# Adaptive-norm block: gated linear attention, Fourier mixing, gated convolutional feed-forward

A Trainium2 kernel in Tile, and a series of changes to it. Each change is traced through the code, then its result is given.

The kernel handles nine tiles of 128 tokens in three groups of three. Each fp32 operand of `mm3` is split into an F32R high part, usually on ScalarE, and a low part on VectorE or GpSimd, and `mm3` multiplies a pair with three TensorE matmuls into one PSUM accumulator. `zmm` streams the input projection while `ORDER` interleaves the steps of three `gla` generators, one per token tile. Intermediate results go through DRAM tiles to `final`, `dft`, `out_mm` and then `ffn`, whose 22 steps run `up` one step ahead of `down`. Dependencies between accesses to the same tile order the engines, and each tag's slot count bounds how many of its tiles are alive at once.

## The inputs

The reference program's inputs, by name, type and shape:

~~~text
x_prompt: float32 [1, 128, 1024]
x_sample: float32 [1, 1024, 1024]
state_gla: float32 [1, 1, 2, 4, 64, 128]
c: float32 [1, 1024]
c_ctx: float32 [1024]
g_pre_mix: float32 [1, 1024]
g_post_mix: float32 [1, 1024]
g_pre_ffn: float32 [1, 1024]
g_post_ffn: float32 [1, 1024]
w_ada: float32 [1, 1024, 6144]
b_ada: float32 [1, 6144]
w_in: float32 [1, 1024, 2080]
w_gate_f: float32 [1, 16, 256]
b_gate_f: float32 [1, 256]
w_gate_b: float32 [1, 16, 256]
b_gate_b: float32 [1, 256]
g_gla: float32 [1, 128]
w_out: float32 [1, 1024, 1024]
w_up: float32 [1, 1024, 5632]
conv_w: float32 [1, 3, 5632]
conv_b: float32 [1, 5632]
w_down: float32 [1, 2816, 1024]
~~~

## The kernel

This version passes the check below. Parts that the changes do not touch are left out, as marked.

~~~python
import math
from collections import deque
from contextlib import ExitStack
import numpy as np
import concourse.bass as bass
import concourse.mybir as mybir
import concourse.tile as tile
F32 = mybir.dt.float32
F32R = mybir.dt.float32r
BF16 = mybir.dt.bfloat16
I32 = mybir.dt.int32
AF = mybir.ActivationFunctionType
ALU = mybir.AluOpType
PSUM = bass.MemoryType.PSUM
DRAM = bass.MemoryType.DRAM
P = 128
D = 1024
KT = D // P
NT = 9
NG = 3
GT = 3
GN = GT * P
HEADS = 4
DFF = 2816
NK = DFF // P
EPS = 1e-6
IN_COLS = 2080
C_F, C_Q, C_K, C_V, C_A, C_G = 0, 512, 768, 1024, 1536, 1568
NV = C_G - C_V
ROWS_A = 68
WR, WB, HB, DB, UB = 6, 5, 10, 3, 3
ZSHARE, ASHARE = 4, 2
_ = None
ORDER = [3, _, _, 0, _, _, _, _, 0, 0, 1, 1, 0, 1, 2, 2, 0, 0, 2, 1, 1, 1, 2, 2, 2]
ORDER_END = 16
CW_ROWS = 88
YK, GK = 3, 5
XI, LI, FN = 7, 4, 8
class Background:
    def __init__(self):
        self.queue = deque()
    def add(self, gen):
        self.queue.append(gen)
    def tick(self, n=1):
        while n > 0 and self.queue:
            try:
                next(self.queue[0])
                n -= 1
            except StopIteration:
                self.queue.popleft()
    def drain(self):
        while self.queue:
            self.tick()
def steps(nk, ni, tail=2):
    tail = min(tail, nk)
    for k in range(nk - tail):
        for i in range(ni):
            yield k, i
    for i in range(ni):
        for k in range(nk - tail, nk):
            yield k, i
class K:
    def __init__(self, tc, io, outs):
        self.tc = tc
        self.nc = tc.nc
        self.io = io
        self.outs = outs
        self.st = tc.nc.scalar
        self.nw = 0
        self.bg = Background()
        self.slow = Background()
    def hi(self, out, src, eng="a"):
        nc = self.nc
        if eng == "a":
            nc.scalar.copy(out, src)
        elif eng == "p":
            nc.gpsimd.tensor_scalar(out, src, 1.0, 0.0, op0=ALU.mult, op1=ALU.add)
        else:
            nc.vector.tensor_copy(out, src)
    def lo(self, out, src, hi, eng="v"):
        e = self.nc.vector if eng == "v" else self.nc.gpsimd
        e.tensor_tensor(out=out, in0=src, in1=hi.bitcast(F32), op=ALU.subtract)
    def wsplit(self, wh, wl, w, share):
        self.nw += 1
        self.split(wh, wl, w, el="p" if self.nw % share == 0 else "v")
    def split(self, out_hi, out_lo, src, eh="a", el="v"):
        self.hi(out_hi, src, eh)
        self.lo(out_lo, src, out_hi, el)
    def mm3(self, out, ah, al, bh, bl, first, last):
        mm = self.nc.tensor.matmul
        mm(out, ah, bh, start=first, stop=False)
        mm(out, ah, bl, start=False, stop=False)
        mm(out, al, bh, start=False, stop=last)
    def rstd(self, pool, ss, n, scale):
        nc = self.nc
        r = pool.tile([P, n], F32, tag="rstd", name="rstd", bufs=4)
        nc.vector.tensor_scalar(r, ss, scale, EPS, op0=ALU.mult, op1=ALU.add)
        nc.gpsimd.tensor_tensor(out=r, in0=r, in1=self.neghalf[:, :n], op=ALU.pow)
        return r
    def run(self):
        tc, nc, io = self.tc, self.nc, self.io
        pool = lambda es, name, **kw: es.enter_context(tc.tile_pool(name=name, reuse_waits="tile", **{"bufs": 1, **kw}))
        with ExitStack() as es:
            self.c = c = pool(es, "const")
            self.hx = pool(es, "hx")
            self.dr = pool(es, "dram", space=DRAM)
            dram = lambda n, w: [self.dr.tile([P, w], F32, name=f"{n}{t}") for t in range(NT)]
            self.d_x1 = dram("dx1_", D)
            self.d_gz, self.d_o, self.d_q = (dram(n, 512) for n in ("dgz", "do", "dq"))
            self.d_zf = self.dr.tile([P, NT, 512], F32, name="dzf")
            self.d_g = self.dr.tile([4, D], F32, name="dgates")
            self.constants()
            self.d_y = self.dr.tile([P, HEADS, NT * P], F32, name="dy")
# ... lines 114 to 120 left out
            def swap():
                ega.close()
                self.dc = pool(edc, "dftc")
            self.swap = swap
            with ExitStack() as e1:
                self.zw = pool(e1, "zw", side="right")
                self.pz = pool(e1, "psz", bufs=4, space=PSUM)
                self.ada_setup()
                self.gla_setup()
                first = self.ada_first()
                next(first)
                self.slow.add(self.ada_rest())
                self.zmm(0, first)
                for g in range(1, NG):
                    self.zmm(g)
                self.slow.drain()
            self.bg.drain()
            with ExitStack() as e2:
                self.dp = pool(e2, "dft", side="right")
                self.pd = pool(e2, "psd", bufs=4, space=PSUM)
                self.pu, self.utag = self.pm, "m"
                for t in (8, 7, 6):
                    self.bg.add(self.final(t, self.gb))
                self.dft()
                self.bg.drain()
# ... lines 146 to 173 left out
    def constants(self):
        nc, c, io = self.nc, self.c, self.io
        self.rc = c.tile([16, P], F32, name="rc")
        self.ra = c.tile([49, P], F32, name="ra")
# ... lines 178 to 181 left out
        self.ident = c.tile([P, P], F32, name="ident")
        nc.sync.dma_start(self.ident, io["k_ident"])
        self.late = [(self.ra[0:16, :], ba[0:16]), (self.ra[16:32, :], ba[24:40]),
                     (self.ra[32:40, :], rows(io["g_pre_mix"])), (self.ra[40:48, :], rows(io["g_pre_ffn"])),
                     (self.ra[48:49, :], io["g_gla"])]
        self.neghalf = c.tile([P, 4], F32, name="neghalf")
        nc.gpsimd.memset(self.neghalf, -0.5)
        self.cw = c.tile([P, 4, 44], F32, name="cw")
        self.cols = c.tile([P, 49], F32, name="cols")
        self.AB = c.tile([P, 2, 2, 2, KT], F32, name="AB")
    def gla_setup(self):
        nc, io, ga, gb, mid = self.nc, self.io, self.ga, self.gb, self.mid
        self.d0 = ga.tile([P, HEADS, P + 1], F32, name="d0")
        nc.vector.memset(self.d0, 1.0)
        nc.vector.memset(self.d0[:, :, 0:1], 0.0)
        self.maskf = gb.tile([P, P], I32, name="maskf")
        self.dbl = gb.tile([P, P], F32, name="dbl")
        self.qd = [gb.tile([P, HEADS, 2, P], F32R, name=f"q{n}") for n in "hl"]
        for q in self.qd:
            nc.gpsimd.memset(q.bitcast(F32), 0.0)
        self.sgn = ga.tile([P, 2], F32, name="sgn")
        nc.gpsimd.memset(self.sgn[0:64, 0:1], 1.0 / 16)
        nc.gpsimd.memset(self.sgn[0:64, 1:2], -1.0 / 16)
        nc.gpsimd.memset(self.sgn[64:128, 0:1], -1.0 / 16)
        nc.gpsimd.memset(self.sgn[64:128, 1:2], 1.0 / 16)
        self.ones = ga.tile([P, 1], F32, name="ones")
        nc.gpsimd.memset(self.ones, 1.0)
        self.zh = ga.tile([P, GN], F32R, name="zh")
        self.zl = ga.tile([P, GN], F32R, name="zl")
        nc.gpsimd.memset(self.zh.bitcast(F32)[0:64], 0.0)
        nc.gpsimd.memset(self.zh.bitcast(F32)[0:1], 1.0)
        nc.gpsimd.memset(self.zl.bitcast(F32)[0:64], 0.0)
        self.sk = [mid.tile([P, HEADS, P], F32, name=f"sk{t}") for t in range(1, NT)]
        self.sk.insert(0, None)
        self.fac = [mid.tile([P, 3, HEADS], F32, name=f"fac{t}") for t in range(NT)]
        self.wg = ga.tile([P, HEADS, P], F32, tag="E", name="wg")
        nc.gpsimd.memset(self.wg, 0.0)
    def gla_loads(self):
        nc, io, ga, wg = self.nc, self.io, self.ga, self.wg
        for o, s in ((0, "f"), (1, "b")):
            hs = slice(64 * o, 64 * o + 64)
            for base in (64, 96):
                nc.sync.dma_start(wg[base + 16 * o:base + 16 + 16 * o, :, hs],
                                  io["w_gate_" + s].rearrange("o r (h d) -> (o r) h d", d=64))
            nc.sync.dma_start(wg[0:1, :, hs], io["b_gate_" + s].rearrange("o (h d) -> o h d", d=64))
        self.wgh = ga.tile([P, HEADS, P], F32R, name="wgh")
        self.wgl = ga.tile([P, HEADS, P], F32R, name="wgl")
        self.split(self.wgh, self.wgl, wg)
        nc.sync.dma_start(self.maskf, io["k_mask"])
        nc.sync.dma_start(self.dbl, io["k_dbl"])
        nc.sync.dma_start(self.sk[1][0:64], io["k_state"][0:64])
        nc.sync.dma_start(self.sk[NT - 1][64:128], io["k_state"][64:128])
    def wtile(self, n=512, first=False):
        zw = self.zw
        if first:
            tag = ("kt", "kh", "vh", "kl", "ah", "vl", "al", "wr")[self.nw % 8]
            bufs = WR if tag == "wr" else 3 if tag[0] == "v" else 2
            w = (zw if tag == "wr" else self.gb).tile([P, n], F32, tag=tag, name="wr", bufs=bufs)
        else:
            w = zw.tile([P, n], F32, tag="wr", name="wr", bufs=WR)
        wh = zw.tile([P, n + 32 if n > 512 else n], F32R, tag="wh", name="wh", bufs=WB)
        wl = zw.tile([P, 512], F32R, tag="wl", name="wl", bufs=WB)
        return w, wh, wl
    def ada_setup(self):
        nc, c, io, zw = self.nc, self.c, self.io, self.zw
        self.load_pc(zw)
        ps = self.pm.tile([P, 512], F32, tag="m", name="ps_c")
        nc.tensor.transpose(ps[:, :16], self.rc, self.ident[:16, :16])
        sc = zw.tile([P, 2, KT], F32, name="sc")
        nc.scalar.activation(sc, ps[:, :16].rearrange("p (s k) -> p s k", s=2), AF.Silu)
        self.sil = st = zw.tile([P, 4 * KT + P], F32R, name="st")
        nc.gpsimd.memset(st.bitcast(F32), 0.0)
        for s in range(2):
            nc.scalar.copy(st[:, s:4 * KT:4], sc[:, s, :])
        for s in range(2):
            nc.vector.tensor_tensor(out=st[:, 2 + s:4 * KT:4], in0=sc[:, s, :],
                                    in1=st[:, s:4 * KT:4].bitcast(F32), op=ALU.subtract)
        self.sel = zw.tile([4, 2], F32, name="sel")
        nc.scalar.dma_start(self.sel, io["k_sel"])
    def ada_half(self, col, res):
# ... lines 262 to 264 left out
        acc = (self.pz if early else self.pm).tile([P, 512], F32, tag="z" if early else "m", name="ada")
# ... lines 266 to 273 left out
        r = zw.tile([4, 512], F32, tag="adar", name="adar", bufs=1)
        nc.scalar.copy(r, acc[0:4, :])
        res.append(r)
    def modulate(self, which, base, n, bcol, gcol):
        nc = self.nc
        ks = slice(4 * n, 4 * n + 4)
        for what in (1, 0):
            res = []
            yield from self.ada_half(base + what * D + n * 512, res)
            pp = self.pm.tile([P, 512], F32, tag="m", name="ps_col")
# ... lines 284 to 294 left out
    def gate(self, i, p):
        nc, io, zw = self.nc, self.io, self.zw
        for n in range(2):
# ... lines 298 to 300 left out
            gq, gb = (zw.tile([2, 512], F32, tag=n, name=n, bufs=1) for n in ("gq", "gb"))
            nc.sync.dma_start(gq, io["g_post_ffn" if i else "g_post_mix"][:, o:o + 512].to_broadcast([2, 512]))
            nc.sync.dma_start(gb, io["b_ada"][:, p * D + o:p * D + o + 512].to_broadcast([2, 512]))
            pp = self.pm.tile([P, 512], F32, tag="m", name="ps_g")
# ... lines 305 to 309 left out
    def ada_first(self):
        nc = self.nc
        for n in range(2):
            for i, _ in enumerate(self.modulate(0, 0, n, 0, 32)):
# ... lines 314 to 316 left out
                if n == 0 and i == LI:
                    for dst, src in self.late:
                        nc.sync.dma_start(dst, src)
                    ps = self.pm.tile([P, 512], F32, tag="m", name="ps_c")
# ... lines 321 to 327 left out
    def ada_rest(self):
        nc, io = self.nc, self.io
        cwr = io["conv_w"].rearrange("o j (k p) -> (o j k) p", p=P)
        cr = [self.zw.tile([CW_ROWS, P], F32, tag="stg", name=f"cr{i}", bufs=2) for i in range(2)]
# ... lines 332 to 334 left out
        for i in range(2):
            ps = self.pm.tile([P, 512], F32, tag="m", name="ps_cw")
# ... lines 337 to 343 left out
    def load_gates(self, i, pool):
        nc = self.nc
        self.G = []
        for s in range(2):
            g = pool.tile([P, D], F32, name=f"G{s}")
            nc.sync.dma_start(g, self.d_g[2 * i + s:2 * i + s + 1, :].to_broadcast([P, D]))
            self.G.append(g)
    def normalise(self, x):
        nc = self.nc
        junk = self.hx.tile([P, D], BF16, tag="junk", name="junk", bufs=1)
        ss = self.hx.tile([P, 1], F32, tag="ss", name="ss", bufs=4)
        nc.scalar.activation(junk, x, AF.Square, accum_out=ss)
        return self.rstd(self.hx, ss, 1, 1.0 / D)
    def to_h(self, xs, g, which, pool, tag, k, hp):
        nc = self.nc
        pp = pool.tile([P, 512], F32, tag=tag, name="ps_x")
# ... lines 360 to 362 left out
        hk = hp.tile([P, GN], F32R, tag="hh", name="hh", bufs=nb)
        lk = hp.tile([P, GN], F32R, tag="hl", name="hl", bufs=nb)
        raw = self.hx.tile([P, GN], F32, tag="hraw", name="hraw", bufs=2)
        A = self.AB[:, which, 0]
        B = self.AB[:, which, 1]
# ... lines 368 to 372 left out
    def load_pc(self, pool):
        self.pc = pool.tile([P, 512], F32, name="pc")
        self.nc.sync.dma_start(self.pc, self.io["k_pc"])
    def xtile(self, t, pool, x):
# ... lines 377 to 382 left out
        if t < 3 and pool is self.zw:
            pr = self.gb.tile([P, 512], F32, tag=("at", "kv")[i], name="pr", bufs=1)
        else:
            pr = pool.tile([P, 512], F32, tag="pr", name="pr", bufs=1)
# ... lines 387 to 391 left out
    def xload(self, g):
        nc = self.nc
        self.xs = xs = []
        for t in range(3 * g, 3 * g + 3):
            x = self.hx.tile([P, D], F32, tag="x", name="x", bufs=3)
            self.xtile(t, self.zw, x)
            r = self.normalise(x)
            nc.vector.tensor_scalar(x, x, r, None, op0=ALU.mult)
            xs.append(x)
    def xprep(self, g):
        self.hnext = []
        for k in range(KT):
            self.hnext.append(self.to_h(self.xs, g, 0, self.pm, "m", k, self.hx))
            yield
    def zmm(self, g, first=None):
        nc, io, zw, ga, gb = self.nc, self.io, self.zw, self.ga, self.gb
        w_in = io["w_in"][0]
        self.h = h = self.hnext
        def weights(col, n):
            cache = {}
            def get(k):
                if k not in cache:
                    w, wh, wl = self.wtile(n)
                    nc.sync.dma_start(w, w_in[k * P:(k + 1) * P, col:col + n])
                    if n > 512:
                        self.hi(wh[:, :n], w)
                        self.lo(wl, w[:, :512], wh[:, :512])
                        self.lo(wh[:, n:], w[:, 512:], wh[:, 512:n])
                    else:
                        self.wsplit(wh, wl, w, ZSHARE)
                    cache[k] = (wh, wl)
                    return cache[k], True
                return cache[k], False
            return get
        def tick(new):
            if new:
                self.bg.tick()
                self.slow.tick()
        acc = [self.pz.tile([P, 512], F32, tag="z", name="zv") for _ in range(4)]
        get = weights(C_V, NV)
        v = [None] * 3
        for k, i in steps(KT, 4):
# ... lines 434 to 455 left out
            else:
                vh = gb.tile([P, 512], F32R, tag="vh", name="vh", bufs=3)
                vl = gb.tile([P, 512], F32R, tag="vl", name="vl", bufs=3)
# ... lines 459 to 463 left out
        def run(order):
            for i in order:
                if callable(i):
                    i()
                elif i is not None:
                    next(gl[i])
                yield
# ... lines 471 to 475 left out
        acc = [self.pz.tile([P, GN], F32, tag="z", name="zqk") for _ in range(4)]
        get = weights(C_Q, 512)
        for k, i in steps(KT, 4):
# ... lines 479 to 482 left out
            if k == KT - 1:
                if i == 0:
                    qk += [ga.tile([P, HEADS, GN], F32, tag=f"qk{j}", name=f"qk{j}") for j in range(2)]
# ... lines 486 to 496 left out
        for name, col in (("f", C_F), ("g", C_G)):
# ... lines 498 to 500 left out
            acc = [self.pz.tile([P, 512], F32, tag="z", name="zt") for _ in range(3)]
            get = weights(col, 512)
            for k, i in steps(KT, 3):
# ... lines 504 to 512 left out
                if name == "g":
                    st = zw.tile([P, 512], F32, tag="stg", name="stg", bufs=2)
                    nc.scalar.activation(st, acc[i], AF.Silu)
                    self.st.dma_start(self.d_gz[t], st)
                else:
                    st = zw.tile([P, 512], F32, tag="stg", name="stf", bufs=2)
                    nc.scalar.copy(st, acc[i])
                    self.st.dma_start(self.d_zf[:, t, :], st)
    def decays(self):
        nc = self.nc
        self.u = u = self.ga.tile([P, 3, HEADS, P + 1], F32, tag="u", name="u")
# ... lines 524 to 526 left out
        y = self.ga.tile([P, 3, HEADS, P], F32, tag="qk1", name="y")
        for h in range(HEADS):
            py = self.pm.tile([P, GN], F32, tag="m", name="ps_y")
# ... lines 530 to 536 left out
    def gla(self, t, dec, qk, v):
# ... lines 538 to 541 left out
        def tmp(tag, dt=F32, bufs=2):
            gp = self.ga if tag in ("E", "ep") else self.gb
            return gp.tile(H3, dt, tag=tag, name=tag, bufs=bufs)
        def bc(col, rows=slice(0, P)):
            n = rows.stop - rows.start
            return col[rows, :, None].to_broadcast([n, HEADS, P])
        fl = lambda a: a.rearrange("p h d -> p (h d)")
        cs = self.ga.tile([P, HEADS, P + 1], F32, tag="cs", name="cs", bufs=1)
# ... lines 550 to 553 left out
        E = tmp("E", bufs=1)
        nc.vector.tensor_tensor(out=E[f], in0=cs[f, :, 1:], in1=bc(Rf, f), op=ALU.subtract)
        nc.vector.tensor_tensor(out=E[b], in0=cs[b, :, 0:P], in1=bc(Rb, b), op=ALU.subtract)
        ep = tmp("ep", bufs=1)
        nc.scalar.activation(ep, E, AF.Exp, scale=self.sgn[:, 0:1])
        nc.scalar.activation(E, E, AF.Exp, scale=self.sgn[:, 1:2])
        fac = self.fac[t]
        nc.vector.tensor_copy(fac[f, 0, :], Rf[f])
        nc.vector.tensor_copy(fac[b, 1, :], Rb[b])
        nc.vector.tensor_tensor(out=fac[f, 1, :], in0=T[f], in1=Rf[f], op=ALU.subtract)
        nc.vector.tensor_tensor(out=fac[b, 0, :], in0=T[b], in1=Rb[b], op=ALU.subtract)
        nc.vector.tensor_copy(fac[:, 2, :], T)
        nc.scalar.activation(fac, fac, AF.Exp, scale=1.0 / 16)
        yield
        q = ep
        nc.gpsimd.tensor_tensor(out=q, in0=qk[0][:, :, ts], in1=ep, op=ALU.mult)
        kt = tmp("kt")
        nc.vector.tensor_tensor(out=kt, in0=qk[1][:, :, ts], in1=E, op=ALU.mult)
        qh, ql = self.qd
        kh, kl = (tmp(n, F32R) for n in ("kh", "kl"))
        for d, r in enumerate((f, b)):
            self.split(qh[r, :, d, :], ql[r, :, d, :], q[r])
        self.split(kh, kl, kt)
        if t > 0:
            self.st.dma_start(self.d_q[t], fl(q))
        yield
        at = tmp("at", bufs=1)
        for h in range(0, HEADS, 2):
            ps = self.pm.tile([P, 2, 2, P], F32, tag="m", name="ps_a")
            for j in range(2):
                self.mm3(ps[:, j], kh[:, h + j, :], kl[:, h + j, :], qh[:, h + j], ql[:, h + j], True, True)
            nc.scalar.copy(at[:, h:h + 2, :], ps[:, :, 1, :])
            nc.vector.copy_predicated(at[:, h:h + 2, :], self.maskf[:, None, :].to_broadcast([P, 2, P]), ps[:, :, 0, :])
        nc.gpsimd.tensor_tensor(out=at, in0=at, in1=self.dbl[:, None, :].to_broadcast(H3), op=ALU.mult)
        ah, al = tmp("ah", F32R), tmp("al", F32R)
        self.split(ah, al, at)
        yield
        vh, vl = v[i]
        po = self.pm.tile(H3, F32, tag="m", name="ps_o")
        for h in range(HEADS):
            s = slice(h * P, (h + 1) * P)
            self.mm3(po[:, h, :], ah[:, h, :], al[:, h, :], vh[:, s], vl[:, s], True, True)
        if t < NT - 3:
            o, kv = tmp("at", bufs=1), tmp("kv", bufs=1)
        else:
            x = self.hx.tile([P, D], F32, tag="x", name="ox", bufs=3).rearrange("p (j h d) -> p j h d", j=2, h=HEADS)
            o, kv = x[:, 0], x[:, 1]
        nc.scalar.copy(o, po)
        self.st.dma_start(self.d_o[t], fl(o))
        yield
        pk = self.pm.tile(H3, F32, tag="m", name="ps_k")
        for h in range(HEADS):
            nc.tensor.transpose(pk[:, h, :], kt[:, h, :], self.ident)
        kth, ktl = tmp("kth", F32R, 1), tmp("ktl", F32R, 1)
        self.split(kth, ktl, pk)
        yield
        pv = self.pm.tile(H3, F32, tag="m", name="ps_v")
        for h in range(HEADS):
            s = slice(h * P, (h + 1) * P)
            self.mm3(pv[:, h, :], kth[:, h, :], ktl[:, h, :], vh[:, s], vl[:, s], True, True)
        nc.vector.tensor_tensor(out=kv, in0=pv, in1=bc(fac[:, 1, :]), op=ALU.mult)
        if t == 0:
            self.st.dma_start(self.outs[2], kv)
        else:
            sk = self.sk
            if t > 1:
                nc.scalar.copy(sk[t - 1][b], kv[b])
            if t < NT - 1:
                nc.gpsimd.tensor_tensor(out=sk[t + 1][f], in0=sk[t][f], in1=bc(fac[:, 2, :], f), op=ALU.mult)
                nc.gpsimd.tensor_tensor(out=sk[t + 1][f], in0=sk[t + 1][f], in1=kv[f], op=ALU.add)
        yield
    def states(self, t, s):
        nc = self.nc
        b = slice(64, 128)
        bc = lambda col, r: col[r, :, None].to_broadcast([r.stop - r.start, HEADS, P])
        sk, fac = self.sk, self.fac[t]
        if t > 1:
            nc.gpsimd.tensor_tensor(out=s[b], in0=sk[t][b], in1=bc(fac[:, 2, :], b), op=ALU.mult)
            nc.gpsimd.tensor_tensor(out=sk[t - 1][b], in0=s[b], in1=sk[t - 1][b], op=ALU.add)
        nc.gpsimd.tensor_tensor(out=s, in0=sk[t], in1=bc(fac[:, 0, :], slice(0, P)), op=ALU.mult)
    def dft_constants(self):
        nc, io, dc = self.nc, self.io, self.dc
        def const(src, shape, name):
            raw = self.zw.tile(shape, F32, tag="wr", name=name + "r", bufs=WR)
            nc.sync.dma_start(raw, src)
            h = dc.tile(shape, F32R, name=name + "h")
            l = dc.tile(shape, F32R, name=name + "l")
            self.split(h, l, raw)
            return h, l
        self.ce, self.co = [], []
        self.csp = const(io["k_csp"], [P, P], "csp")
        yield
        self.cd = const(io["k_cd"], [P, 2, P], "cd")
        yield
        for lst, src, n, m in ((self.ce, "k_cse", "ce", 2), (self.co, "k_cso", "co", 4)):
            for t in range(m):
                lst.append(const(io[src][t], [P, 512], f"{n}{t}"))
                yield
    def dft(self):
        nc, io, dp = self.nc, self.io, self.dp
        H3 = [P, HEADS, P]
        def psum(shape):
            return self.pd.tile(shape, F32, tag="d", name="ps_d")
        csp, cd, ce, co = self.csp, self.cd, self.ce, self.co
        def tmp(tag, dt=F32R, bufs=2):
            return dp.tile(H3, dt, tag=tag, name=tag, bufs=bufs)
        def load(h):
            z = dp.tile([P, 8, P], F32, tag="zs", name="zs", bufs=2)
            nc.sync.dma_start(z, self.d_zf[:, 1:, h * P:(h + 1) * P])
            return z
# ... lines 664 to 677 left out
        qs = dp.tile([P, HEADS, 64], F32, tag="qs", name="qsp", bufs=2)
        nc.scalar.copy(qs, pq)
        yp = dp.tile(H3, F32, tag="ys", name="yp", bufs=2)
# ... lines 681 to 685 left out
        def second(h, odd, ah, al, y):
# ... lines 687 to 694 left out
            qs = dp.tile([P, 256], F32, tag="qs", name="qs", bufs=2)
# ... lines 696 to 705 left out
        for h in range(HEADS):
# ... lines 707 to 709 left out
            y = dp.tile([P, 1024], F32, tag="ys", name="ys", bufs=2)
            for odd in range(2):
# ... lines 712 to 723 left out
                ah = dp.tile([P, 512], F32R, tag="abh", name="abh", bufs=2)
                al = dp.tile([P, 512], F32R, tag="abl", name="abl", bufs=2)
# ... lines 726 to 729 left out
                else:
                    for p in range(2):
                        for t in range(2):
                            self.mm3(pa[:, p * 256:p * 256 + 256], eh[:, 2 * p + t, :], el[:, 2 * p + t, :],
                                     *(a[:, t * 256:t * 256 + 256] for a in m[p]), t == 0, t == 1)
                    pick = lambda a: a.rearrange("p (c two) -> p two c", two=2)
                    self.split(pick(ah), pick(al), pa.rearrange("p (two c) -> p two c", two=2))
                if pend is not None:
                    second(*pend)
                if h > 0:
                    self.bg.tick(2)
                pend = (h, odd, ah, al, y)
        second(*pend)
    def final(self, t, op):
        nc = self.nc
        H3 = [P, HEADS, P]
        fl = lambda a: a.rearrange("p h d -> p (h d)")
        names = {} if op is not self.gb else dict(
            gz="kh", fo="kl", fq="at", sh="ah", sl="al", fqh="kth", fql="ktl", sq="kv", st="st")
        def tmp(tag, dt=F32, bufs=2):
            tag = names.get(tag, tag)
            if names:
                bufs = 1 if tag in ("at", "kth", "ktl", "kv", "st") else 2
            return op.tile(H3, dt, tag=tag, name=tag, bufs=bufs)
        i = t % 3
        if i == 2:
            self.mxn = [[self.hx.tile([P, GN], F32R, tag=n, name=n, bufs=HB) for _ in range(HEADS)]
                        for n in ("hh", "hl")]
        mx = self.mxn
        gz, o = tmp("gz"), tmp("fo")
        nc.sync.dma_start(fl(gz), self.d_gz[t])
        nc.sync.dma_start(fl(o), self.d_o[t])
        if t > 0:
            st = tmp("st", bufs=1)
            self.states(t, st)
            q = tmp("fq")
            nc.sync.dma_start(fl(q), self.d_q[t])
            sh, sl, qh, ql = (tmp(n, F32R, 1) for n in ("sh", "sl", "fqh", "fql"))
            self.split(sh, sl, st)
            self.split(qh, ql, q)
            yield
            ps = self.pu.tile(H3, F32, tag=self.utag, name="ps_i")
            for h in range(HEADS):
                self.mm3(ps[:, h, :], qh[:, h, :], ql[:, h, :], sh[:, h, :], sl[:, h, :], True, True)
            nc.vector.tensor_tensor(out=o, in0=ps, in1=o, op=ALU.add)
        sq = tmp("sq", BF16, 1)
        ss = self.hx.tile([P, HEADS], F32, tag="ss4", name="ss4", bufs=3)
        for h in range(HEADS):
            nc.scalar.activation(sq[:, h, :], o[:, h, :], AF.Square, accum_out=ss[:, h:h + 1])
        r = self.rstd(self.hx, ss, HEADS, 1.0 / P)
        for h in range(HEADS):
            nc.vector.scalar_tensor_tensor(gz[:, h, :], o[:, h, :], r[:, h:h + 1], gz[:, h, :],
                                           op0=ALU.mult, op1=ALU.mult)
        yield
        pt = self.pu.tile(H3, F32, tag=self.utag, name="ps_t")
        for h in range(HEADS):
            nc.tensor.transpose(pt[:, h, :], gz[:, h, :], self.ident)
        s = slice(i * P, (i + 1) * P)
        for h in range(HEADS):
            gain = self.cols[:, 48:49]
            nc.scalar.activation(mx[0][h][:, s], pt[:, h, :], AF.Copy, scale=gain)
            nc.vector.scalar_tensor_tensor(mx[1][h][:, s], pt[:, h, :], gain, mx[0][h][:, s].bitcast(F32),
                                           op0=ALU.mult, op1=ALU.subtract)
        yield
    def wide(self, src, cache, k):
        nc, wd = self.nc, self.wd
        new = k not in cache
        if new:
            w = wd.tile([P, D], F32, tag="dr", name="dr", bufs=2)
            nc.sync.dma_start(w, src[k * P:(k + 1) * P, :])
            wh = wd.tile([P, D], F32R, tag="dh", name="dh", bufs=DB)
            wl = wd.tile([P, D], F32R, tag="dl", name="dl", bufs=DB)
            self.split(wh, wl, w)
            cache[k] = (wh, wl)
        return cache[k], new
    def out_mm(self, g):
        nc, io, op = self.nc, self.io, self.oa
        mx = self.mxn
        acc = [self.pa.tile([P, 2, 512], F32, tag="acc", name="acc") for _ in range(3)]
        yh, yl = (op.tile([P, HEADS, GN], F32R, tag=f"y{j}", name=f"y{j}", bufs=1) for j in range(2))
        order = [4, 5, 6, 7, 0, 1, 2, 3]
        for k, i in steps(KT, 3):
            kk = order[k]
            if kk not in self.wout:
                w = self.wo.tile([P, D], F32, tag="or", name="or", bufs=2)
                nc.sync.dma_start(w, io["w_out"][0, kk * P:(kk + 1) * P, :])
                self.wout[kk] = [self.wo.tile([P, D], F32R, name=f"o{n}{kk}") for n in "hl"]
                self.split(*self.wout[kk], w)
            wh, wl = self.wout[kk]
            if k == YK and i == 0:
                for h in range(HEADS):
                    yr = op.tile([P, GN], F32, tag="yr", name="yr", bufs=2)
# ... lines 822 to 836 left out
            if k == KT - 1:
                t = 3 * g + i
                hx = g == 2 or g == 1 and i == 0
                x = (self.hx if hx else op).tile([P, D], F32, tag="x", name="xr", bufs=3 if hx else 2)
                self.xtile(t, op, x)
                self.post(op, acc[i], x, self.G[0 if t == 0 else 1], self.d_x1[t])
        self.bg.drain()
    def post(self, pool, acc, x, G, dst, add="p", st=None):
        st = st or self.st
        nc = self.nc
        fa = acc.rearrange("p n c -> p (n c)")
        r = self.normalise(fa)
        y = pool.tile([P, D], F32, tag="yo", name="yo", bufs=1)
        nc.vector.scalar_tensor_tensor(y, fa, r, G, op0=ALU.mult, op1=ALU.mult)
        (nc.gpsimd if add == "p" else nc.vector).tensor_tensor(out=x, in0=y, in1=x, op=ALU.add)
        st.dma_start(dst, x)
    def norm2(self, g):
        nc = self.nc
        xs = []
        for t in range(3 * g, 3 * g + 3):
            x = self.hx.tile([P, D], F32, tag="x", name="x", bufs=3)
            self.tc.keep_in_program_order(nc.sync.dma_start(x, self.d_x1[t]))
            r = self.normalise(x)
            nc.vector.tensor_scalar(x, x, r, None, op0=ALU.mult)
            xs.append(x)
            yield
        self.hnext = []
        hp = self.fp if g == 1 else self.hx
        for k in range(KT):
            self.hnext.append(self.to_h(xs, g, 1, self.pu, "u", k, hp))
            yield
    def ffn(self, g):
        nc, io, fp = self.nc, self.io, self.fp
        w_up, w_down = io["w_up"][0], io["w_down"][0]
        h = self.hnext
        acc = [self.pa.tile([P, 2, 512], F32, tag="acc", name="acc") for _ in range(3)]
        def up(kk, raws, j):
            res = []
            for half in range(2):
                idx = half * NK + kk
                wh = self.fu.tile([P, KT, P], F32R, tag="uh", name="uh", bufs=UB)
                wl = self.fu.tile([P, KT, P], F32R, tag="ul", name="ul", bufs=UB)
                self.split(wh, wl, raws[half][:, :, j * P:(j + 1) * P], eh="a" if half else "p")
                pu = self.pu.tile([P, GN], F32, tag="u", name="ps_u")
                for k in range(KT):
                    self.mm3(pu, wh[:, k, :], wl[:, k, :], *h[k], k == 0, k == KT - 1)
                t1 = fp.tile([P, GN], F32, tag=f"t{half}", name=f"t{half}", bufs=2)
                cwc = lambda n: self.cw[:, n, idx:idx + 1]
                nc.scalar.activation(t1, pu, AF.Identity, bias=cwc(3), scale=cwc(1))
                pv = pu.rearrange("p (s c) -> p s c", c=64)
                tv = t1.rearrange("p (s c) -> p s c", c=64)
                for n, dst, src in ((0, slice(1, 64), slice(0, 63)), (2, slice(0, 63), slice(1, 64))):
                    nc.vector.scalar_tensor_tensor(tv[:, :, dst], pv[:, :, src], cwc(n), tv[:, :, dst],
                                                   op0=ALU.mult, op1=ALU.add)
                if g == 0:
                    nc.vector.scalar_tensor_tensor(t1[:, 64:65], pu[:, 63:64], cwc(0), t1[:, 64:65],
                                                   op0=ALU.mult, op1=ALU.add)
                    nc.vector.scalar_tensor_tensor(t1[:, 63:64], pu[:, 64:65], cwc(2), t1[:, 63:64],
                                                   op0=ALU.mult, op1=ALU.add)
                res.append(t1)
            val, gate = res
            nc.scalar.activation(gate, gate, AF.Silu)
            a = fp.tile([P, GN], F32, tag="a", name="a", bufs=2)
            nc.vector.tensor_tensor(out=a, in0=val, in1=gate, op=ALU.mult)
            ah = fp.tile([P, GN], F32R, tag="ah", name="ah", bufs=4)
            al = fp.tile([P, GN], F32R, tag="al", name="al", bufs=4)
            self.split(ah, al, a)
            return ah, al
        cache = {}
        acts = {}
        def down(kk, i):
            (wh, wl), _ = self.wide(w_down, cache, kk)
            ah, al = acts[kk]
            s = slice(i * P, (i + 1) * P)
            for n in range(2):
                ns = slice(n * 512, n * 512 + 512)
                self.mm3(acc[i][:, n, :], ah[:, s], al[:, s], wh[:, ns], wl[:, ns], kk == 0, kk == NK - 1)
        for kk in range(NK):
            j = kk % 2
            if j == 0:
                raws = []
                for half in range(2):
                    raw = self.fr.tile([P, KT, 2 * P], F32, tag=f"ur{half}", name=f"ur{half}", bufs=2)
                    o = half * DFF + kk * P
                    nc.sync.dma_start(raw, w_up[:, o:o + 2 * P].rearrange("(k p) c -> p k c", p=P))
                    raws.append(raw)
            acts[kk] = up(kk, raws, j)
            if g == 2 and kk == 1:
                self.load_gates(1, fp)
            if 0 < kk < NK - 1:
                for i in range(3):
                    down(kk - 1, i)
            if kk == 8 and g:
                self.bg.add(self.norm2(g - 1))
            if kk >= 8:
                self.bg.tick()
        self.bg.drain()
        for i in range(3):
            t = 3 * g + i
            x = fp.tile([P, D], F32, tag="x1", name="x1", bufs=3)
            nc.sync.dma_start(x, self.d_x1[t])
            down(NK - 2, i)
            down(NK - 1, i)
            dst = self.outs[0] if t == 0 else self.outs[1][(t - 1) * P:t * P, :]
            self.post(fp, acc[i], x, self.G[0 if t == 0 else 1], dst, "v" if g == 0 else "p",
                      nc.sync if g == 0 else None)
def _constants():
    f = np.float32
    quarter = D // 4
    omega = (f(1.0) / (f(10000.0) ** (np.arange(quarter, dtype=f) / f(quarter)))).astype(f)
    emb = lambda n: (lambda a: np.concatenate([np.sin(a), np.cos(a)], axis=-1).astype(f))(
        np.arange(n, dtype=f)[:, None] * omega)
    pr, pc = emb(16), emb(64)
    j, i = np.arange(P)[:, None], np.arange(P)[None, :]
    n = np.arange(512, dtype=np.int64)[:, None]
    w = lambda prod, m: 2 * np.pi * (prod % m) / m
    s = 1.0 / math.sqrt(1024 * P)
    ke, n4 = np.arange(512), np.arange(256, dtype=np.int64)[:, None]
    k4 = np.arange(256)
    a4 = [2 * np.where(k4 <= 128, k4, k4 - 128), 2 * (k4 % 128) + 1]
# ... lines 957 to 977 left out
def kernel(**inputs):
# ... lines 979 to 982 left out
    def give(name, a):
        a = np.ascontiguousarray(a)
        arrays[f"in_{name}_dram"] = a
        io[name] = nc.dram_tensor(f"in_{name}_dram", a.shape, mybir.dt.from_np(a.dtype), kind="ExternalInput").ap()
# ... lines 987 to 995 left out
    outs = [nc.dram_tensor(f"out_{i}_dram", s, F32, kind="ExternalOutput").ap() for i, s in enumerate(shapes)]
# ... lines 997 to 1003 left out
~~~

## The check

Each version is built for the chip and then run in the instruction-level simulator with its race detector on. The run must end, and the outputs must be finite and agree with the reference within bounds. A version can fail by a data race (a PSUM bank conflict among them), a semaphore race, a deadlock, NaN or inf, wrong values, a read of memory that it has not written, or a refusal by the build. The simulator fills memory that was never written with NaN and refuses most reads of bytes that still belong to an earlier tile. Tile gives a tile its slot at its first write; tiles of one tag take their slots in the order in which the code first writes them, while other ready work may be reordered; a deadlock over slots is found when the kernel is built.

## Change 1, to the kernel above

This one passes the check and is taken as given; a later change starts from it.

~~~diff
--- before.py
+++ after.py
@@ -745,11 +745,11 @@
         H3 = [P, HEADS, P]
         fl = lambda a: a.rearrange("p h d -> p (h d)")
         names = {} if op is not self.gb else dict(
-            gz="kh", fo="kl", fq="at", sh="ah", sl="al", fqh="kth", fql="ktl", sq="kv", st="st")
+            gz="kh", fo="kl", fq="at", sh="ah", sl="al", fqh="kth", fql="ktl", sq="kv")
         def tmp(tag, dt=F32, bufs=2):
             tag = names.get(tag, tag)
             if names:
-                bufs = 1 if tag in ("at", "kth", "ktl", "kv", "st") else 2
+                bufs = 1 if tag in ("at", "kth", "ktl", "kv") else 2
             return op.tile(H3, dt, tag=tag, name=tag, bufs=bufs)
         i = t % 3
         if i == 2:
~~~

## Change 2, to the kernel above

~~~diff
--- before.py
+++ after.py
@@ -36,6 +36,7 @@
 CW_ROWS = 88
 YK, GK = 3, 5
 XI, LI, FN = 7, 4, 8
+LAST = 3
 class Background:
     def __init__(self):
         self.queue = deque()
@@ -86,9 +87,11 @@
     def split(self, out_hi, out_lo, src, eh="a", el="v"):
         self.hi(out_hi, src, eh)
         self.lo(out_lo, src, out_hi, el)
-    def mm3(self, out, ah, al, bh, bl, first, last):
+    def mm3(self, out, ah, al, bh, bl, first, last, pin=False):
         mm = self.nc.tensor.matmul
-        mm(out, ah, bh, start=first, stop=False)
+        m = mm(out, ah, bh, start=first, stop=False)
+        if pin:
+            self.tc.keep_in_program_order(m)
         mm(out, ah, bl, start=False, stop=False)
         mm(out, al, bh, start=False, stop=last)
     def rstd(self, pool, ss, n, scale):
@@ -850,6 +853,23 @@
         nc.vector.scalar_tensor_tensor(y, fa, r, G, op0=ALU.mult, op1=ALU.mult)
         (nc.gpsimd if add == "p" else nc.vector).tensor_tensor(out=x, in0=y, in1=x, op=ALU.add)
         st.dma_start(dst, x)
+    def post_halves(self, pool, acc, x, G, dst):
+        nc = self.nc
+        junk = self.hx.tile([P, D], BF16, tag="junk", name="junk", bufs=1)
+        ss = self.hx.tile([P, 2], F32, name="ssh")
+        r = self.hx.tile([P, 1], F32, tag="rstd", name="rstd", bufs=4)
+        y = pool.tile([P, D], F32, tag="yo", name="yo", bufs=1)
+        half = [slice(0, 512), slice(512, D)]
+        for n in range(2):
+            nc.scalar.activation(junk[:, half[n]], acc[:, n, :], AF.Square, accum_out=ss[:, n:n + 1])
+        nc.vector.tensor_scalar(r, ss[:, 0:1], 1.0 / D, EPS, op0=ALU.mult, op1=ALU.add)
+        nc.vector.scalar_tensor_tensor(r, ss[:, 1:2], 1.0 / D, r, op0=ALU.mult, op1=ALU.add)
+        nc.gpsimd.tensor_tensor(out=r, in0=r, in1=self.neghalf[:, :1], op=ALU.pow)
+        for n, st in enumerate((nc.scalar, nc.sync)):
+            c = half[n]
+            nc.vector.scalar_tensor_tensor(y[:, c], acc[:, n, :], r, G[:, c], op0=ALU.mult, op1=ALU.mult)
+            (nc.vector if n else nc.gpsimd).tensor_tensor(out=x[:, c], in0=y[:, c], in1=x[:, c], op=ALU.add)
+            st.dma_start(dst[:, c], x[:, c])
     def norm2(self, g):
         nc = self.nc
         xs = []
@@ -904,13 +924,13 @@
             return ah, al
         cache = {}
         acts = {}
-        def down(kk, i):
+        def down(kk, i, pin=False, ns=range(2)):
             (wh, wl), _ = self.wide(w_down, cache, kk)
             ah, al = acts[kk]
             s = slice(i * P, (i + 1) * P)
-            for n in range(2):
-                ns = slice(n * 512, n * 512 + 512)
-                self.mm3(acc[i][:, n, :], ah[:, s], al[:, s], wh[:, ns], wl[:, ns], kk == 0, kk == NK - 1)
+            for n in ns:
+                cs = slice(n * 512, n * 512 + 512)
+                self.mm3(acc[i][:, n, :], ah[:, s], al[:, s], wh[:, cs], wl[:, cs], kk == 0, kk == NK - 1, pin)
         for kk in range(NK):
             j = kk % 2
             if j == 0:
@@ -923,7 +943,7 @@
             acts[kk] = up(kk, raws, j)
             if g == 2 and kk == 1:
                 self.load_gates(1, fp)
-            if 0 < kk < NK - 1:
+            if 0 < kk < NK - LAST + 1:
                 for i in range(3):
                     down(kk - 1, i)
             if kk == 8 and g:
@@ -931,6 +951,9 @@
             if kk >= 8:
                 self.bg.tick()
         self.bg.drain()
+        for kk in range(NK - LAST, NK - 1):
+            for i in range(2):
+                down(kk, i, g == 0)
         for i in range(3):
             t = 3 * g + i
             x = fp.tile([P, D], F32, tag="x1", name="x1", bufs=3)
~~~

This sets `LAST = 3`, adds pinning to `mm3` and `down`, defines `post_halves`, and issues some late `down` calls before the `x1` loop. Two things are to be checked: whether the main loop, the added loop and the `x1` loop together give each `acc[i]` every `kk` exactly once, and whether the three `dh` and `dl` slots and four `ah` and `al` slots cover the delayed products.

`NK` is 22 and `LAST` is 3. The main loop's `0 < kk < NK - LAST + 1` admits `kk` 1 to 19, so `down(kk - 1, i)` covers steps 0 to 18 on all three accumulators. The added loop runs `range(19, 21)` for `i` 0 and 1, giving them 19 and 20. The `x1` loop still holds `down(NK - 2, i)` and `down(NK - 1, i)`, which are 20 and 21 for every `i`.

So `acc[0]` and `acc[1]` receive step 20 twice, and `acc[2]` never receives step 19. `start` is set only at `kk == 0`, so the second 20 adds to the sum and nothing clears it. The loops are the same for every `g`, so all nine token tiles are wrong: tile 0 in `self.outs[0]`, the other eight in `self.outs[1]`. `self.outs[2]` is stored by `gla` and does not pass here.

The slots do suffice. Steps 19, 20 and 21 fill the three `dh` and `dl` slots and need three of the four `ah` and `al` slots. The build therefore finishes, every access is ordered, and only the sums are wrong.

Verdict: it gives wrong values.

Result: the version gave wrong values.

~~~text
output 0 (1, 128, 1024): relative error 1.456e-01 (under 2e-2 is asked for); farthest at (0, 108, 182): 47.708370208740234 for 3.5481035709381104
output 1 (1, 1024, 1024): relative error 1.677e-01 (under 2e-2 is asked for); farthest at (0, 627, 240): 12.608659744262695 for -45.73721694946289
output 2 (1, 1, 2, 4, 64, 128): relative error 5.709e-06 (under 2e-2 is asked for); farthest at (0, 0, 1, 0, 27, 51): -336.9255676269531 for -336.9289855957031
~~~

## Change 3, to the kernel above

~~~diff
--- before.py
+++ after.py
@@ -31,8 +31,8 @@
 WR, WB, HB, DB, UB = 6, 5, 10, 3, 3
 ZSHARE, ASHARE = 4, 2
 _ = None
-ORDER = [3, _, _, 0, _, _, _, _, 0, 0, 1, 1, 0, 1, 2, 2, 0, 0, 2, 1, 1, 1, 2, 2, 2]
-ORDER_END = 16
+ORDER = [3, _, _, 0, _, _, _, _, 0, 1, 1, _, 2, 2, 0, 1, 0, 0, 2, 1, 0, 1, 2, 1, 2, 2]
+ORDER_END = 14
 CW_ROWS = 88
 YK, GK = 3, 5
 XI, LI, FN = 7, 4, 8
~~~

This changes the interleaving of the three `gla` generators in `ORDER` and lowers `ORDER_END` from 16 to 14. Two things are to be checked: whether the two-buffer tags `kt`, `kh` and `kl` can free a slot for the group's third tile without a cycle of waits, and whether the `self.qd` pair still holds a tile's own query split when that tile's `ps_a` matmuls read it.

Each `gla` generator has six steps. Step two writes `kt`, `kh`, `kl` and the query split, step three reads keys and queries into `ps_a`, and step five transposes `kt` into `pk`. Generator 2 reaches step two at index 13, with both `kt` slots held by generators 0 and 1. Generator 0 takes steps three, four and five at indices 14, 16 and 17; generator 2 takes step three at 18. In the order of the `m` tiles, `pk` of generator 0 thus precedes the third tile's `ps_a`. Nothing in generator 0's steps reads the third `kt`, so its slot comes free and no circle forms.

`self.qd` is one pair made in `gla_setup`, with no rotation. Step two overwrites it at indices 8, 10 and 13, for generators 0, 1 and 2. Step three reads it at 14, 15 and 18.

The reads at 14 and 15 are ordered behind the write at 13, so the first two tiles of each group multiply their keys with the third tile's queries. Every access is ordered, so no race appears. The wrong scores reach `d_o` and outputs 0 and 1; `kv`, stored as output 2, uses no query.

Verdict: it gives wrong values.

Result: the version gave wrong values.

~~~text
output 0 (1, 128, 1024): relative error 1.404e+00 (under 2e-2 is asked for); farthest at (0, 86, 136): -85.24186706542969 for 193.87489318847656
output 1 (1, 1024, 1024): relative error 1.045e+00 (under 2e-2 is asked for); farthest at (0, 44, 226): 165.37667846679688 for -123.21907043457031
output 2 (1, 1, 2, 4, 64, 128): relative error 5.709e-06 (under 2e-2 is asked for); farthest at (0, 0, 1, 0, 27, 51): -336.9255676269531 for -336.9289855957031
~~~

## Change 4, to the kernel above

This one passes the check and is taken as given; a later change starts from it.

~~~diff
--- before.py
+++ after.py
@@ -86,9 +86,11 @@
     def split(self, out_hi, out_lo, src, eh="a", el="v"):
         self.hi(out_hi, src, eh)
         self.lo(out_lo, src, out_hi, el)
-    def mm3(self, out, ah, al, bh, bl, first, last):
+    def mm3(self, out, ah, al, bh, bl, first, last, pin=False):
         mm = self.nc.tensor.matmul
-        mm(out, ah, bh, start=first, stop=False)
+        m = mm(out, ah, bh, start=first, stop=False)
+        if pin:
+            self.tc.keep_in_program_order(m)
         mm(out, ah, bl, start=False, stop=False)
         mm(out, al, bh, start=False, stop=last)
     def rstd(self, pool, ss, n, scale):
~~~

## Change 5, on top of change 4

~~~diff
--- before.py
+++ after.py
@@ -36,6 +36,7 @@
 CW_ROWS = 88
 YK, GK = 3, 5
 XI, LI, FN = 7, 4, 8
+LAST = 3
 class Background:
     def __init__(self):
         self.queue = deque()
@@ -852,6 +853,23 @@
         nc.vector.scalar_tensor_tensor(y, fa, r, G, op0=ALU.mult, op1=ALU.mult)
         (nc.gpsimd if add == "p" else nc.vector).tensor_tensor(out=x, in0=y, in1=x, op=ALU.add)
         st.dma_start(dst, x)
+    def post_halves(self, pool, acc, x, G, dst):
+        nc = self.nc
+        junk = self.hx.tile([P, D], BF16, tag="junk", name="junk", bufs=1)
+        ss = self.hx.tile([P, 2], F32, name="ssh")
+        r = self.hx.tile([P, 1], F32, tag="rstd", name="rstd", bufs=4)
+        y = pool.tile([P, D], F32, tag="yo", name="yo", bufs=1)
+        half = [slice(0, 512), slice(512, D)]
+        for n in range(2):
+            nc.scalar.activation(junk[:, half[n]], acc[:, n, :], AF.Square, accum_out=ss[:, n:n + 1])
+        nc.vector.tensor_scalar(r, ss[:, 0:1], 1.0 / D, EPS, op0=ALU.mult, op1=ALU.add)
+        nc.vector.scalar_tensor_tensor(r, ss[:, 1:2], 1.0 / D, r, op0=ALU.mult, op1=ALU.add)
+        nc.gpsimd.tensor_tensor(out=r, in0=r, in1=self.neghalf[:, :1], op=ALU.pow)
+        for n, st in enumerate((nc.scalar, nc.sync)):
+            c = half[n]
+            nc.vector.scalar_tensor_tensor(y[:, c], acc[:, n, :], r, G[:, c], op0=ALU.mult, op1=ALU.mult)
+            (nc.vector if n else nc.gpsimd).tensor_tensor(out=x[:, c], in0=y[:, c], in1=x[:, c], op=ALU.add)
+            st.dma_start(dst[:, c], x[:, c])
     def norm2(self, g):
         nc = self.nc
         xs = []
@@ -906,13 +924,13 @@
             return ah, al
         cache = {}
         acts = {}
-        def down(kk, i):
+        def down(kk, i, pin=False, ns=range(2)):
             (wh, wl), _ = self.wide(w_down, cache, kk)
             ah, al = acts[kk]
             s = slice(i * P, (i + 1) * P)
-            for n in range(2):
-                ns = slice(n * 512, n * 512 + 512)
-                self.mm3(acc[i][:, n, :], ah[:, s], al[:, s], wh[:, ns], wl[:, ns], kk == 0, kk == NK - 1)
+            for n in ns:
+                cs = slice(n * 512, n * 512 + 512)
+                self.mm3(acc[i][:, n, :], ah[:, s], al[:, s], wh[:, cs], wl[:, cs], kk == 0, kk == NK - 1, pin)
         for kk in range(NK):
             j = kk % 2
             if j == 0:
@@ -925,7 +943,7 @@
             acts[kk] = up(kk, raws, j)
             if g == 2 and kk == 1:
                 self.load_gates(1, fp)
-            if 0 < kk < NK - 1:
+            if 0 < kk < NK - LAST + 1:
                 for i in range(3):
                     down(kk - 1, i)
             if kk == 8 and g:
@@ -933,12 +951,21 @@
             if kk >= 8:
                 self.bg.tick()
         self.bg.drain()
+        for kk in range(NK - LAST, NK - 1):
+            for i in range(2):
+                down(kk, i, g == 0)
         for i in range(3):
             t = 3 * g + i
             x = fp.tile([P, D], F32, tag="x1", name="x1", bufs=3)
             nc.sync.dma_start(x, self.d_x1[t])
-            down(NK - 2, i)
-            down(NK - 1, i)
+            if g == 0 and i == 2:
+                for n in range(2):
+                    for kk in range(NK - LAST, NK):
+                        down(kk, i, True, (n,))
+                self.post_halves(fp, acc[i], x, self.G[1], self.outs[1][(t - 1) * P:t * P, :])
+                continue
+            for kk in range(NK - 1 if i < 2 else NK - LAST, NK):
+                down(kk, i, g == 0)
             dst = self.outs[0] if t == 0 else self.outs[1][(t - 1) * P:t * P, :]
             self.post(fp, acc[i], x, self.G[0 if t == 0 else 1], dst, "v" if g == 0 else "p",
                       nc.sync if g == 0 else None)
~~~

This delays and regroups the last three `down` steps of `ffn`, pins them for `g == 0`, and finishes that group's third tile through `post_halves`. Two things are to be checked: whether each `acc[i]` receives every `kk` exactly once while its `dh`, `dl`, `ah` and `al` tiles remain live, and whether `post_halves` forms `r` from both `ss` columns before scaling either half.

`NK` is 22 and `LAST` is 3. The main loop covers steps 0 to 18 on all three accumulators. The added loop gives 19 and 20 to `i` 0 and 1, and the last loop gives them 21. `i` 2 gets `range(19, 22)`, in group 0 once per half through `(n,)`. Each half receives 22 products, 21 last. Steps 19 to 21 fill the three `dh` and `dl` slots, and this call opens no further one; `ah` and `al` have four slots, and step 18's products are traced before `up` of step 20. Each pin directly follows its own matmul, before the next is traced.

A half of `acc` is 512 fp32 values, one whole bank by the Trainium skill's page on PSUM, so half 0 can be read while matmuls write half 1.

In `post_halves` the two `Square` passes fill `ss[:, 0:1]` and `ss[:, 1:2]`. `r` becomes the first over `D` plus `EPS`, then adds the second over `D`, then is raised to -0.5. Both scalings read `r` after that write, so each half uses the full row's mean square. `t` is 2 here, which matches `self.G[1]` and its rows of `self.outs[1]`.

Verdict: it passes the check.

Result: the version passed the check.

## Change 6, on top of change 1

~~~diff
--- before.py
+++ after.py
@@ -31,8 +31,8 @@
 WR, WB, HB, DB, UB = 6, 5, 10, 3, 3
 ZSHARE, ASHARE = 4, 2
 _ = None
-ORDER = [3, _, _, 0, _, _, _, _, 0, 0, 1, 1, 0, 1, 2, 2, 0, 0, 2, 1, 1, 1, 2, 2, 2]
-ORDER_END = 16
+ORDER = [3, _, _, 0, _, _, _, _, 0, 1, 1, _, 2, 2, 0, 0, 1, 1, 2, 2, 0, 0, 1, 1, 2, 2]
+ORDER_END = 14
 CW_ROWS = 88
 YK, GK = 3, 5
 XI, LI, FN = 7, 4, 8
@@ -139,6 +139,7 @@
                 self.dp = pool(e2, "dft", side="right")
                 self.pd = pool(e2, "psd", bufs=4, space=PSUM)
                 self.pu, self.utag = self.pm, "m"
+                self.Sb = self.S
                 for t in (8, 7, 6):
                     self.bg.add(self.final(t, self.gb))
                 self.dft()
@@ -196,9 +197,6 @@
         nc.vector.memset(self.d0[:, :, 0:1], 0.0)
         self.maskf = gb.tile([P, P], I32, name="maskf")
         self.dbl = gb.tile([P, P], F32, name="dbl")
-        self.qd = [gb.tile([P, HEADS, 2, P], F32R, name=f"q{n}") for n in "hl"]
-        for q in self.qd:
-            nc.gpsimd.memset(q.bitcast(F32), 0.0)
         self.sgn = ga.tile([P, 2], F32, name="sgn")
         nc.gpsimd.memset(self.sgn[0:64, 0:1], 1.0 / 16)
         nc.gpsimd.memset(self.sgn[0:64, 1:2], -1.0 / 16)
@@ -214,6 +212,7 @@
         self.sk = [mid.tile([P, HEADS, P], F32, name=f"sk{t}") for t in range(1, NT)]
         self.sk.insert(0, None)
         self.fac = [mid.tile([P, 3, HEADS], F32, name=f"fac{t}") for t in range(NT)]
+        self.S = mid.tile([P, HEADS, P], F32, name="S")
         self.wg = ga.tile([P, HEADS, P], F32, tag="E", name="wg")
         nc.gpsimd.memset(self.wg, 0.0)
     def gla_loads(self):
@@ -229,14 +228,12 @@
         self.split(self.wgh, self.wgl, wg)
         nc.sync.dma_start(self.maskf, io["k_mask"])
         nc.sync.dma_start(self.dbl, io["k_dbl"])
-        nc.sync.dma_start(self.sk[1][0:64], io["k_state"][0:64])
-        nc.sync.dma_start(self.sk[NT - 1][64:128], io["k_state"][64:128])
+        nc.sync.dma_start(self.S, io["k_state"])
     def wtile(self, n=512, first=False):
         zw = self.zw
         if first:
-            tag = ("kt", "kh", "vh", "kl", "ah", "vl", "al", "wr")[self.nw % 8]
-            bufs = WR if tag == "wr" else 3 if tag[0] == "v" else 2
-            w = (zw if tag == "wr" else self.gb).tile([P, n], F32, tag=tag, name="wr", bufs=bufs)
+            tag = ("kt", "qh", "ql", "kh", "kl", "ah", "al", "wr")[self.nw % 8]
+            w = (zw if tag == "wr" else self.gb).tile([P, n], F32, tag=tag, name="wr", bufs=WR if tag == "wr" else 2)
         else:
             w = zw.tile([P, n], F32, tag="wr", name="wr", bufs=WR)
         wh = zw.tile([P, n + 32 if n > 512 else n], F32R, tag="wh", name="wh", bufs=WB)
@@ -569,21 +566,20 @@
         nc.gpsimd.tensor_tensor(out=q, in0=qk[0][:, :, ts], in1=ep, op=ALU.mult)
         kt = tmp("kt")
         nc.vector.tensor_tensor(out=kt, in0=qk[1][:, :, ts], in1=E, op=ALU.mult)
-        qh, ql = self.qd
-        kh, kl = (tmp(n, F32R) for n in ("kh", "kl"))
-        for d, r in enumerate((f, b)):
-            self.split(qh[r, :, d, :], ql[r, :, d, :], q[r])
+        qh, ql, kh, kl = (tmp(n, F32R) for n in ("qh", "ql", "kh", "kl"))
+        self.split(qh, ql, q)
         self.split(kh, kl, kt)
         if t > 0:
             self.st.dma_start(self.d_q[t], fl(q))
         yield
+        pf = self.pm.tile(H3, F32, tag="m", name="ps_f")
+        pb = self.pm.tile(H3, F32, tag="m", name="ps_b")
+        for h in range(HEADS):
+            for pp, r in ((pf, f), (pb, b)):
+                self.mm3(pp[:, h, :], kh[r, h, :], kl[r, h, :], qh[r, h, :], ql[r, h, :], True, True)
         at = tmp("at", bufs=1)
-        for h in range(0, HEADS, 2):
-            ps = self.pm.tile([P, 2, 2, P], F32, tag="m", name="ps_a")
-            for j in range(2):
-                self.mm3(ps[:, j], kh[:, h + j, :], kl[:, h + j, :], qh[:, h + j], ql[:, h + j], True, True)
-            nc.scalar.copy(at[:, h:h + 2, :], ps[:, :, 1, :])
-            nc.vector.copy_predicated(at[:, h:h + 2, :], self.maskf[:, None, :].to_broadcast([P, 2, P]), ps[:, :, 0, :])
+        nc.scalar.copy(at, pb)
+        nc.vector.copy_predicated(at, self.maskf[:, None, :].to_broadcast(H3), pf)
         nc.gpsimd.tensor_tensor(out=at, in0=at, in1=self.dbl[:, None, :].to_broadcast(H3), op=ALU.mult)
         ah, al = tmp("ah", F32R), tmp("al", F32R)
         self.split(ah, al, at)
@@ -615,22 +611,23 @@
         if t == 0:
             self.st.dma_start(self.outs[2], kv)
         else:
-            sk = self.sk
-            if t > 1:
-                nc.scalar.copy(sk[t - 1][b], kv[b])
+            sk, S = self.sk[t], self.S
+            nc.scalar.copy(sk[b], kv[b])
+            nc.gpsimd.tensor_tensor(out=sk[f], in0=S[f], in1=bc(fac[:, 0, :], f), op=ALU.mult)
             if t < NT - 1:
-                nc.gpsimd.tensor_tensor(out=sk[t + 1][f], in0=sk[t][f], in1=bc(fac[:, 2, :], f), op=ALU.mult)
-                nc.gpsimd.tensor_tensor(out=sk[t + 1][f], in0=sk[t + 1][f], in1=kv[f], op=ALU.add)
-        yield
-    def states(self, t, s):
+                nc.gpsimd.tensor_tensor(out=S[f], in0=S[f], in1=bc(fac[:, 2, :], f), op=ALU.mult)
+                nc.gpsimd.tensor_tensor(out=S[f], in0=S[f], in1=kv[f], op=ALU.add)
+        yield
+    def backward(self, t):
         nc = self.nc
         b = slice(64, 128)
-        bc = lambda col, r: col[r, :, None].to_broadcast([r.stop - r.start, HEADS, P])
-        sk, fac = self.sk, self.fac[t]
+        bc = lambda col: col[b, :, None].to_broadcast([64, HEADS, P])
+        sk, fac, S = self.sk[t], self.fac[t], self.Sb
         if t > 1:
-            nc.gpsimd.tensor_tensor(out=s[b], in0=sk[t][b], in1=bc(fac[:, 2, :], b), op=ALU.mult)
-            nc.gpsimd.tensor_tensor(out=sk[t - 1][b], in0=s[b], in1=sk[t - 1][b], op=ALU.add)
-        nc.gpsimd.tensor_tensor(out=s, in0=sk[t], in1=bc(fac[:, 0, :], slice(0, P)), op=ALU.mult)
+            self.Sb = n = self.mid.tile([P, HEADS, P], F32, tag="Sb", name="Sb", bufs=2)
+            nc.gpsimd.tensor_tensor(out=n[b], in0=S[b], in1=bc(fac[:, 2, :]), op=ALU.mult)
+            nc.gpsimd.tensor_tensor(out=n[b], in0=n[b], in1=sk[b], op=ALU.add)
+        nc.gpsimd.tensor_tensor(out=sk[b], in0=S[b], in1=bc(fac[:, 0, :]), op=ALU.mult)
     def dft_constants(self):
         nc, io, dc = self.nc, self.io, self.dc
         def const(src, shape, name):
@@ -760,12 +757,11 @@
         nc.sync.dma_start(fl(gz), self.d_gz[t])
         nc.sync.dma_start(fl(o), self.d_o[t])
         if t > 0:
-            st = tmp("st", bufs=1)
-            self.states(t, st)
+            self.backward(t)
             q = tmp("fq")
             nc.sync.dma_start(fl(q), self.d_q[t])
             sh, sl, qh, ql = (tmp(n, F32R, 1) for n in ("sh", "sl", "fqh", "fql"))
-            self.split(sh, sl, st)
+            self.split(sh, sl, self.sk[t])
             self.split(qh, ql, q)
             yield
             ps = self.pu.tile(H3, F32, tag=self.utag, name="ps_i")
~~~

This reorders `gla` steps, replaces `self.qd` with per-tile `qh` and `ql`, splits scores into `pf` and `pb`, and carries state in `S` and `Sb`. Two things are to be checked: whether `S`, `Sb` and `sk[t]` give each tile the state and factors it had before, and whether the third `kt` can get a slot given the first-write order of the `m` tiles.

`S[f]` starts from `io["k_state"]`. Step six of `gla` stores `S[f]` times `fac[:, 0, :]` in `sk[t][f]`, then scales `S[f]` by `fac[:, 2, :]` and adds `kv[f]`. `backward` forms the next `Sb` from `S[b]` times `fac[:, 2, :]` plus the `kv` kept in `sk[t][b]`, and only then overwrites `sk[b]` with `S[b]` times `fac[:, 0, :]`. These are the earlier recurrences, so the states hold.

`kt` has two slots. Step two runs at `ORDER` indices 8, 10 and 13, so the third `kt` needs a slot of the first two. Their last reader is `nc.tensor.transpose(pk[:, h, :], kt[:, h, :], self.ident)` in step five, at indices 20 and 22. Generator 2 opens `pf` in step three, at index 18.

`pf` and `pk` share tag `m`, whose tiles are first written in code order, so both `pk` tiles come after the third `pf`. That `pf` reads `kh` and `kl`, split from the third `kt`. The third `kt` waits for a slot, the slot for `pk`, `pk` for `pf`, and `pf` for the third `kt`. The number of `m` slots does not matter, and later groups pile up behind.

Verdict: it deadlocks.

Result: the version deadlocked.

~~~text
DeadlockException: Deadlock detected!
Tile x_2787 (needed by I-2788, InstDMACopy from kernel.py::379) is waiting for a slot of tag 'x' (without tag= or offset=, a tile's tag is its name) of pool 'hx' (bufs=3); all of that tag's slots are held by x_1434, x_1448, x_1462.
Tile pr_2803 (needed by I-2804, InstDMACopy from kernel.py::385) is waiting for a slot of tag 'pr' (without tag= or offset=, a tile's tag is its name) of pool 'zw' (bufs=1); all of that tag's slots are held by pr_2789.
Tile u_3526 (needed by I-3527, InstMemset from kernel.py::521) is waiting for a slot of tag 'u' (without tag= or offset=, a tile's tag is its name) of pool 'glaa' (bufs=1); all of that tag's slots are held by u_2193.
[cut]
~~~
